# A change to a kernel

A Trainium2 kernel in Tile. Each change is traced through the code before it is run; then its result is given, and at the end why.

## The inputs

From the reference program:

~~~python
D_MODEL = 1024
BATCH = 1
SEQ = 512
DEPTH = 1
CTX_LEN = 256
GRID_W = 64
N_BRANCHES = 2
EPS = 1e-6
F32 = jnp.float32
DN_HEADS = 8
DN_DK = 128
DN_DV = 128
DN_CONV = 5
DN_CHUNK = 64
MLA_HEADS = 8
MLA_Q_RANK = 384
MLA_KV_RANK = 256
MLA_NOPE = 128
MLA_ROPE = 64
MLA_QK_DIM = MLA_NOPE + MLA_ROPE
MLA_V = 128
Q_BLOCK = 128
ROPE_BASE = 10000.0
N_EXPERTS = 16
EC_CAPACITY = 2
EXPERT_FF = 1408
DN_QKV_DIM = 2 * DN_HEADS * DN_DK + DN_HEADS * DN_DV
OFF_Z = DN_QKV_DIM
OFF_ALPHA = OFF_Z + DN_HEADS * DN_DV
OFF_BETA = OFF_ALPHA + 2 * DN_HEADS
OFF_CQ = OFF_BETA + 2 * DN_HEADS
OFF_CKV = OFF_CQ + MLA_Q_RANK
OFF_KROPE = OFF_CKV + MLA_KV_RANK
OFF_GATE = OFF_KROPE + MLA_ROPE
D_IN = OFF_GATE + N_BRANCHES * D_MODEL
IN_OFFSETS = (OFF_Z, OFF_ALPHA, OFF_BETA, OFF_CQ, OFF_CKV, OFF_KROPE, OFF_GATE)
kernel_name = "hybrid_deltanet_mla_ec_moe_dit_block"
_drawn_inputs = setup_inputs
def setup_inputs(seed: int = 0) -> dict:
    key = jax.random.key(seed)
    ks = jax.random.split(key, 26)
    d = D_MODEL
    nrm = lambda k, shape, scale: jax.random.normal(k, shape, F32) * scale
    gain = lambda k, n: 1.0 + 0.02 * jax.random.normal(k, (DEPTH, n), F32)
    dt = jnp.exp(jax.random.uniform(ks[10], (DEPTH, 2, DN_HEADS), F32, math.log(1e-3), math.log(1e-1)))
    return {
        'x': nrm(ks[0], (BATCH, SEQ, d), 1.0),
        'c': nrm(ks[1], (BATCH, d), 1.0),
        'ctx': nrm(ks[2], (BATCH, CTX_LEN, d), 1.0),
        'c_ctx': nrm(ks[3], (d,), 1.0),
        'ada_w': nrm(ks[4], (DEPTH, d, 6 * d), d ** -0.5),
        'ada_b': nrm(ks[5], (DEPTH, 6 * d), 0.02),
        'norm1_g': gain(ks[6], d),
        'norm2_g': gain(ks[7], d),
        'w_in': nrm(ks[8], (DEPTH, d, D_IN), d ** -0.5),
        'conv_w': nrm(ks[9], (DEPTH, DN_CONV, DN_QKV_DIM), DN_CONV ** -0.5),
        'a_log': jnp.log(jax.random.uniform(ks[11], (DEPTH, 2, DN_HEADS), F32, 1.0, 16.0)),
        'dt_bias': dt + jnp.log(-jnp.expm1(-dt)),
        'dn_norm_g': gain(ks[12], DN_DV),
        'w_out_a': nrm(ks[13], (DEPTH, DN_HEADS * DN_DV, d), (DN_HEADS * DN_DV) ** -0.5),
        'q_a_norm_g': gain(ks[14], MLA_Q_RANK),
        'w_uq': nrm(ks[15], (DEPTH, MLA_Q_RANK, MLA_HEADS * MLA_QK_DIM), MLA_Q_RANK ** -0.5),
        'kv_a_norm_g': gain(ks[16], MLA_KV_RANK),
        'w_ukv': nrm(ks[17], (DEPTH, MLA_KV_RANK, MLA_HEADS * (MLA_NOPE + MLA_V)), MLA_KV_RANK ** -0.5),
        'q_norm_g': gain(ks[18], MLA_QK_DIM),
        'k_norm_g': gain(ks[19], MLA_QK_DIM),
        'w_out_b': nrm(ks[20], (DEPTH, MLA_HEADS * MLA_V, d), (MLA_HEADS * MLA_V) ** -0.5),
        'w_o': nrm(ks[21], (DEPTH, d, d), d ** -0.5),
        'router_w': nrm(ks[22], (DEPTH, d, N_EXPERTS), d ** -0.5),
        'w_gate': nrm(ks[23], (DEPTH, N_EXPERTS, d, EXPERT_FF), d ** -0.5),
        'w_up': nrm(ks[24], (DEPTH, N_EXPERTS, d, EXPERT_FF), d ** -0.5),
        'w_down': nrm(ks[25], (DEPTH, N_EXPERTS, EXPERT_FF, d), EXPERT_FF ** -0.5),
    }
def setup_inputs(seed=0):
    import zlib
    import numpy as np
    out = dict(_drawn_inputs(seed))
    spreads = {}
    factors = {'norm1_g': 3.512,
     'norm2_g': 2.926,
     'dn_norm_g': 4.648,
     'q_a_norm_g': 8.0,
     'kv_a_norm_g': 8.0,
     'q_norm_g': 8.0,
     'k_norm_g': 8.0}
    for name, (base, spread) in spreads.items():
        noise = np.random.default_rng([zlib.crc32(name.encode()), seed]).standard_normal(out[name].shape)
        drawn = base * np.exp(spread * noise) if base else spread * noise
        out[name] = jnp.asarray(drawn.astype(out[name].dtype))
    for name, factor in factors.items():
        out[name] = (out[name] * factor).astype(out[name].dtype)
    return out
~~~

## The kernel

This version passes the check below. Parts that the changes do not touch are left out, as marked.

~~~python
import math
from contextlib import ExitStack
from itertools import chain
import numpy as np
import concourse.bass as bass
import concourse.tile as tile
from concourse import mybir
from concourse._compat import with_exitstack
F32 = mybir.dt.float32
F32R = mybir.dt.float32r
BF16 = mybir.dt.bfloat16
AF = mybir.ActivationFunctionType
OP = mybir.AluOpType
AX = mybir.AxisListType
PSUM = bass.MemoryType.PSUM
DRAM = bass.MemoryType.DRAM
P = 128
D = 1024
KT = 8
SEQ = 512
CTX = 256
TOK = SEQ + CTX
NH = 8
EPS = 1e-6
RANK_Q = 384
RANK_KV = 256
ROPE = 64
QKD = 192
NE = 16
CAP = 64
FF = 1408
C_Q, C_K, C_V, C_Z, C_AL, C_CQ, C_CKV, C_KR, C_GT = 0, 1024, 2048, 3072, 4096, 4128, 4512, 4768, 4832
PRM = dict(yh=2, ne=2, me=7, eb=5, xl=4, zr=3.5, ring=(3, 1, 2, 6, 7, 8, 0, 4, 5), d3=3, ma=1, s3=1, r3=1.5, p0=40, h0=41, jc=100, c1=5, c2=1, ql=7, ql2=1, xe='ddap', p2=1, pin=7, qb=1, sl=0, wb=2, da=3, rb=3, mf=0, wv=1, yl=14, ai=4, am=130, ph=112, pp=113, va=110, sc=120, ld=1.22, la=1.0, lm=1.44, cm=1.03, stop=0, seed=None, gc=(0, 0, 4, 16, 16), ch=3, hp=0, rk=20, rz=30, rc=40, rg=25, ra=45, aa=2, lat=1.0, zp=1, gpre=1, ahead=6, rgate=10)
STEP_F = [4, 5, 0, 1, 2, 3]
STEP_B = [5, 4, 3, 2, 1, 0]
_COLS = {}
# ... lines 37 to 69 left out
CONST = _const_array()
class _Job:
    def __init__(self, gen, after, lock):
        self.gen, self.after, self.need, self.guard = gen, list(after), lock, None
        self.done, self.ready, self.holds = False, 0.0, False
class _Emit:
    def __init__(self):
        self.jobs, self.clock, self.owner = [], 0.0, None
    def add(self, rank, gen, after=(), lock=False):
        j = _Job(gen, after, lock)
        j.rank = rank
        self.jobs.append(j)
        self.jobs.sort(key=lambda x: x.rank)
        return j
# ... lines 84 to 114 left out
    def until(self, *jobs):
        while any(not j.done for j in jobs):
            self.step()
def mm3(nc, out, wh, wl, xh, xl, first, last):
    nc.tensor.matmul(out, wh, xh, start=first, stop=False)
    nc.tensor.matmul(out, wh, xl, start=False, stop=False)
    nc.tensor.matmul(out, wl, xh, start=False, stop=last)
class _Pinned:
    def __init__(self, tc, engine):
        self._tc, self._e = tc, engine
    def __getattr__(self, name):
        f = getattr(self._e, name)
        return lambda *a, **kw: self._tc.keep_in_program_order(f(*a, **kw))
class _Together:
    def __init__(self, tc, engine):
        self._tc, self._e, self._first = tc, engine, True
    def __getattr__(self, name):
        f = getattr(self._e, name)
        def call(*a, **kw):
            if self._first:
                self._first = False
                return f(*a, **kw)
            with self._tc.high_priority():
                return self._tc.keep_in_program_order(f(*a, **kw))
        return call
@with_exitstack
def hybrid_block(ctx: ExitStack, tc: tile.TileContext, I, out, dbg=None):
    nc = tc.nc
    dbg = dbg or {}
    def tap(name, ap):
        if name in dbg:
            nc.sync.dma_start(dbg[name], ap)
    def opened(**kw):
        cm = tc.tile_pool(bufs=1, **kw)
        return cm.__enter__(), lambda: cm.__exit__(None, None, None)
    def kept(**kw):
        return ctx.enter_context(tc.tile_pool(bufs=1, **kw))
    LATE = dict(reuse_waits="tile")
    NCST = _COLS["cos"][0]
    cp = kept(name="cp")
    ce, ce_close = opened(name="ce")
    sm_cm = tc.tile_pool(name="sm", bufs=2)
    sm = sm_cm.__enter__()
    dr = kept(name="dr", space=DRAM)
    st_cm = tc.tile_pool(name="st", bufs=2)
    st = st_cm.__enter__()
# ... lines 161 to 164 left out
    def pmm(shape, name):
        return ps.tile(shape, F32, tag="mm", name=name, bufs=2)
    flip = [0]
    def ptr(shape, name):
        flip[0] ^= 1
        return ps.tile(shape, F32, tag=f"t{flip[0]}", name=name)
    def pdn(shape, name):
        return psd.tile(shape, F32, tag="dn", name=name, bufs=4)
    CUT = [0, _COLS["half"][1], _COLS["iota"][1], NCST]
    csts = [pool.tile([P, b - a], F32, name=f"cst{i}") for i, (pool, a, b) in enumerate(zip((cp, cp, ce), CUT, CUT[1:]))]
    nc.sync.dma_start(csts[0], I["cst"][:, 0:CUT[1]])
    def K(n):
        a, b = _COLS[n]
        i = sum(a >= c for c in CUT[1:])
        return csts[i][:, a - CUT[i]:b - CUT[i]]
    ident = K("ident")
    ya_d = [dr.tile([2 * P, SEQ], F32, name=f"ya_d{p}") for p in range(4)]
    yb_d = [dr.tile([2 * P, SEQ], F32, name=f"yb_d{p}") for p in range(4)]
    ma_d = dr.tile([D, SEQ], F32, name="ma_d")
    cq_d = dr.tile([RANK_Q, SEQ], F32, name="cq_d")
    ckv_d = dr.tile([RANK_KV, TOK], F32, name="ckv_d")
    gt_d = dr.tile([2 * D, SEQ], F32, name="gt_d")
    mod_d = dr.tile([2, D], F32, name="mod_d")
    def rsqrt(out_ap, in_ap, scale):
        nc.gpsimd.tensor_scalar(out_ap, in_ap, scale, EPS, op0=OP.mult, op1=OP.add)
        nh = K("nh")
        for _ in range(len(out_ap.shape) - 2):
            nh = nh.unsqueeze(2)
        nc.gpsimd.tensor_tensor(out_ap, out_ap, nh.to_broadcast(list(out_ap.shape)), op=OP.pow)
    cl = ce.tile([P, KT, 32], F32, name="cl")
# ... lines 195 to 198 left out
    abw = gp.tile([P, KT, 96], F32, name="abw")
    alv = gp.tile([P, 2, 16], F32, name="alv")
    vw, vw_close = opened(name="vw")
    vr, vr_close = opened(name="vr")
    VR = vr.tile([P, 2, P], F32, name="VR")
    xn = []
    for t in range(6):
        xt = vw.tile([P, D], F32, name=f"xt{t}")
# ... lines 207 to 210 left out
    VOFF = {}
# ... lines 212 to 222 left out
    ss0 = vr.tile([P, 6], F32, name="ss0")
    junk0 = st.tile([P, D], BF16, tag="whi", name="junk0")
    XT = vr.tile([P, KT, TOK], F32, name="XT")
    VT = cp.tile([P, row], F32, name="VT")
    CW = ce.tile([P, 120], F32, name="CW")
    V = lambda n: VT[:, VOFF[n][0]:VOFF[n][1]]
    CWv = CW.rearrange("p (t f) -> p t f", t=5)
    mods = {}
    def ada(q, raw_tile, banks, ahead):
        raws, pa = [], []
        def load(n):
            for k in range(len(raws), min(KT, n)):
                raw = raw_tile(f"aw{q}_{k}")
                nc.sync.dma_start(raw, I["ada_w"][0, k * P:(k + 1) * P, q * D:(q + 1) * D])
                raws.append(raw)
# ... lines 238 to 252 left out
        r = cp.tile([P, KT, 2], F32, name=f"mod{q}")
# ... lines 254 to 263 left out
        if q in (2, 5):
            pr = banks([KT, P], f"pr{q}")
            rc = ce.tile([P, KT], F32, name=f"rc{q}")
            nc.vector.tensor_copy(rc, r[:, :, 0])
            nc.tensor.transpose(pr, rc, ident)
            rr = ce.tile([KT, P], F32, name=f"rr{q}")
# ... lines 270 to 272 left out
    def load_split(src, kt, m, name, lo_eng=None, tiles=None):
        raw, wh, wl = tiles or (st.tile([P, kt, m], F32, tag="raw", name=f"raw_{name}", **RAW),
                                st.tile([P, kt, m], F32R, tag="whi", name=f"wh_{name}", **WB),
                                st.tile([P, kt, m], F32R, tag="wlo", name=f"wl_{name}", **WB))
        issued[name] = nc.sync.dma_start(raw, src).ins
        nc.scalar.activation(wh, raw, AF.Copy)
        (lo_eng or nc.vector).tensor_sub(wl, raw, wh.bitcast(F32))
        return wh, wl
    em = _Emit()
    em.tc = tc
    NB = 4
    TE, SE, VE, GP = (_Pinned(tc, e) for e in (nc.tensor, nc.scalar, nc.vector, nc.gpsimd))
    HT = [hp.tile([P, 2, 2, 2, SEQ], F32R, tag=f"h{i}", name=f"ht{i}") for i in range(2)]
    HT = [HT[i // 2][:, i % 2] for i in range(NB)]
    HC = hq.tile([P, 3, 2, 2, CTX], F32R, tag="V", name="hc0")
    HC = [HC[:, i] for i in range(3)] + [hq.tile([P, 2, 2, CTX], F32R, tag="QN", name="hc1")]
    hx = lambda k, l: HT[k // 2][:, k % 2, l]
    hc = lambda k, l: HC[k // 2][:, k % 2, l]
    SEG = ((slice(0, 512), 0), (slice(512, TOK), 1))
    md = ce.tile([P, NB, 2, 2, 2], F32, name="md")
    gs1 = ce.tile([P, NB, 2, 2], F32, name="gs1")
    FIRST = (("k0", C_K), ("q0", C_Q), ("v0", C_V), ("k1", C_K + P))
    first = {}
    aq, raws = [], []
    def load_block(i):
        a = vr.tile([P, 2, KT, 2 * P], F32, tag="aq", name=f"aq{i}", bufs=3)
        for l in (1, 0):
            nc.sync.dma_start(a[:, l], I["ada_w"][0, :, l * D + i * 256:l * D + i * 256 + 256].rearrange("(k p) c -> p k c", p=P))
        aq.append(a)
    def load_first(j):
        nm, c0 = FIRST[j]
        raw = st.tile([P, KT, P], F32, tag="raw", name=f"raw_{nm}")
        nc.sync.dma_start(raw, w_in[:, :, c0:c0 + P])
        raws.append(raw)
    def split_first(j):
        nm, _ = FIRST[j]
        if j < 2:
            w = [st.tile([P, KT, P], F32R, tag=("whi", "wlo")[l], name=f"wf{j}{l}") for l in range(2)]
        else:
            w = [vw.tile([P, KT, P], F32R, tag=f"xt{2 * j - 2 + l}", name=f"wf{j}{l}") for l in range(2)]
        SE.activation(w[0], raws[j], AF.Copy)
        GP.tensor_sub(w[1], raws[j], w[0].bitcast(F32))
        first[nm] = (w, pdn([P, 512], f"pl_{nm}"))
    def vectors():
        pt = ptr([P, 2, P], "ptv")
        TE.transpose(pt[:, 0, :row], VR[:row, 0, :], ident[:row, :row])
        TE.transpose(pt[:, 1, :120], VR[:120, 1, :], ident[:120, :120])
        VE.tensor_copy(VT, pt[:, 0, :row])
        VE.tensor_copy(CW, pt[:, 1, :120])
        SE.activation(cl[:, :, 0:2].rearrange("p k m -> p m k"),
                      VT[:, 0:16].rearrange("p (m k) -> p m k", k=KT), AF.Silu)
    def norm(t):
        SE.activation(junk0, xn[t], AF.Square, accum_out=ss0[:, t:t + 1])
        rsqrt(ss0[:, t:t + 1], ss0[:, t:t + 1], 1.0 / D)
        VE.tensor_scalar(xn[t], xn[t], ss0[:, t:t + 1], None, op0=OP.mult)
    def tokens(k):
        pl = (pmm if k in (4, 5) else pdn)([P, 512], f"pl{k}")
        for t in range(4):
            TE.transpose(pl[:, t * P:(t + 1) * P], xn[t][:, k * P:(k + 1) * P], ident)
        if k < 4:
            VE.tensor_copy(XT[:, k, 0:512], pl)
        else:
            SE.activation(XT[:, k, 0:512], pl, AF.Copy)
    def tokens_ctx(k):
        pc = ptr([P, 256], f"pcx{k}")
        for t in range(2):
            TE.transpose(pc[:, t * P:(t + 1) * P], xn[4 + t][:, k * P:(k + 1) * P], ident)
        SE.activation(XT[:, k, 512:], pc, AF.Copy)
    def modulate(i):
# ... lines 342 to 347 left out
        m = vw.tile([P, 512], F32, tag="ms", name=f"ms{i}", bufs=2)
# ... lines 349 to 362 left out
        for sl, j in SEG:
            if j:
                yield
            for kk in range(2):
                k, h = 2 * i + kk, (HC if j else HT)[i][:, kk]
                if j == 0:
                    ys[kk] = vw.tile([P, TOK], F32, tag=f"xt{kk}", name=f"hm{k}")
# ... lines 370 to 377 left out
    def begin(i, *names):
        for nm in names:
            w, pl = first[nm]
            for q, l in ((0, 0), (0, 1), (1, 0)):
                for k in (2 * i, 2 * i + 1):
                    TE.matmul(pl, w[q][:, k], hx(k, l), start=(k + q + l == 0), stop=(k == KT - 1 and q == 1))
# ... lines 384 to 441 left out
    abh = st.tile([P, KT, 96], F32R, tag="whi", name="abh")
    abl = st.tile([P, KT, 96], F32R, tag="wlo", name="abl")
    nc.scalar.activation(abh, abw, AF.Copy)
    nc.vector.tensor_sub(abl, abw, abh.bitcast(F32))
    def proj(c0, m, name, ctx_=False, w=None):
        pl = None
        if name in first:
# ... lines 449 to 464 left out
    cx, cx_close = opened(name="cx", side="right", **LATE)
    G3 = [P, 6, 16]
    ab = st.tile([P, 6, 96], F32, name="ab", bufs=1)
    beta = st.tile(G3, F32, name="beta", bufs=1)
    gg = st.tile(G3, F32, name="gg", bufs=1)
    eg = st.tile(G3, F32, name="eg", bufs=1)
    neg = st.tile(G3, F32, name="neg", bufs=1)
    aT = st.tile(G3, F32, name="aT", bufs=1)
    dss = st.tile(G3, F32, name="dss", bufs=1)
    def gates():
        pl, pc = yield from proj(0, 96, "ab", True, (abh, abl))
        abT = gp.tile([96, TOK], F32, name="abT")
# ... lines 477 to 479 left out
        for t0, t1 in ((0, 4), (4, 6)):
            p_ = ptr([P, 4, 96], f"pab{t0}")
            for t in range(t0, t1):
                nc.tensor.transpose(p_[:, t - t0, :], abT[:, t * P:(t + 1) * P], ident[:96, :96])
            nc.vector.tensor_copy(ab[:, t0:t1], p_[:, :t1 - t0])
        b3 = lambda ap: ap.unsqueeze(1).to_broadcast(G3)
        xg = gp.tile(G3, F32, name="xg")
        e = gp.tile(G3, F32, name="e")
        u = gp.tile(G3, F32, name="u")
        lnu = gp.tile(G3, F32, name="lnu")
        nc.vector.tensor_add(xg, ab[:, :, 0:16], b3(alv[:, 1]))
        nc.vector.tensor_scalar(u, xg, -1.0, None, op0=OP.mult)
        nc.vector.tensor_tensor(e, xg, u, op=OP.min)
        nc.scalar.activation(alv[:, 0], alv[:, 0], AF.Exp)
        nc.scalar.activation(e, e, AF.Exp)
        nc.scalar.activation(beta, ab[:, :, 16:32], AF.Exp, scale=-1.0)
        nc.vector.tensor_scalar(u, e, 1.0, None, op0=OP.add)
        nc.scalar.activation(lnu, u, AF.Ln)
        nc.vector.tensor_scalar(u, u, -1.0, None, op0=OP.add)
        z0 = gp.tile(G3, F32, name="z0")
# ... lines 500 to 504 left out
        nc.vector.tensor_mul(lnu, lnu, u)
        nc.vector.scalar_tensor_tensor(xg, xg, 0.0, lnu, op0=OP.max, op1=OP.add)
        nc.vector.scalar_tensor_tensor(xg, xg, -1.0, b3(alv[:, 0]), op0=OP.mult, op1=OP.mult)
        nc.vector.tensor_scalar(beta, beta, 1.0, None, op0=OP.add)
        nc.vector.reciprocal(beta, beta)
        yield 0.5, 8, None
        pg = ptr([P, 4, 6, 16], "pg")
        for i, (mf, mb) in enumerate((("ut", "lt"), ("utc", "ltc"), ("sf", "sb"))):
            nc.tensor.matmul(pg[:, i, :, 0:8], K(mf), xg[:, :, 0:8], start=True, stop=True)
            nc.tensor.matmul(pg[:, i, :, 8:16], K(mb), xg[:, :, 8:16], start=True, stop=True)
        nc.tensor.matmul(pg[:, 3], K("ones"), xg, start=True, stop=True)
        dsc = gp.tile(G3, F32, name="dsc")
        nc.vector.tensor_scalar(gg[:, :, 0:8], pg[:, 1, :, 0:8], -1.0, None, op0=OP.mult)
        nc.vector.tensor_copy(gg[:, :, 8:16], pg[:, 1, :, 8:16])
        nc.scalar.activation(eg, pg[:, 0], AF.Exp)
        nc.scalar.activation(dsc, pg[:, 2], AF.Exp)
        nc.scalar.activation(aT, pg[:, 3], AF.Exp)
        nc.vector.tensor_scalar(neg, eg, -1.0, None, op0=OP.mult)
        nc.vector.tensor_mul(dsc[:, :, 0:8], dsc[:, :, 0:8], beta[:, :, 0:8])
        for s in range(6):
            nc.gpsimd.tensor_copy(dss[:, s, 0:8], dsc[:, STEP_F[s], 0:8])
            nc.gpsimd.tensor_copy(dss[:, s, 8:16], dsc[:, STEP_B[s], 8:16])
        yield 0.6, 0, None
        tap("gg", gg)
        tap("eg", eg)
        tap("beta", beta)
    junk = st.tile([P, QKD], BF16, name="junk", bufs=1)
    def conv(pl, pc, ft, y, name):
        n_ = TOK if pc is not None else SEQ
        x = cx.tile([P, TOK], F32, tag="cx", name=f"cx_{name}", bufs=3)
# ... lines 535 to 538 left out
        for src, o, n in segs:
            nc.scalar.activation(y[:, o:o + n], src, AF.Copy, scale=w(2))
            for j in (0, 1, 3, 4):
                a, b = max(0, 2 - j), min(n, n + 2 - j)
                nc.vector.scalar_tensor_tensor(y[:, o + a:o + b], x[:, o + a + j - 2:o + b + j - 2], w(j),
                                               y[:, o + a:o + b], op0=OP.mult, op1=OP.add)
        nc.scalar.activation(y[:, :n_], y[:, :n_], AF.Silu)
    def to_tokens(y, nt, name):
        for t0 in range(0, nt, 4):
            n = min(4, nt - t0)
            p_ = ptr([P, 4, P], f"ptn_{name}{t0}")
            for t in range(n):
                nc.tensor.transpose(p_[:, t], y[:, (t0 + t) * P:(t0 + t + 1) * P], ident)
            yield p_, t0, n
    def power(out_ap, in_ap, which):
        c = K(which)
        for _ in range(len(out_ap.shape) - 2):
            c = c.unsqueeze(2)
        nc.gpsimd.tensor_tensor(out_ap, in_ap, c.to_broadcast(list(out_ap.shape)), op=OP.pow)
    QK, QV, Z = {}, {}, {}
    NK, SK, RQ = {}, {}, {}
    def pair_tiles(p):
        if p in QK:
            return
        pool = dp if p % 2 else dq
        QK[p] = pool.tile([P, 2, 2, TOK], F32, tag="qk", name=f"qk{p}")
        QV[p] = pool.tile([P, 2, SEQ + TOK], F32, tag="qv", name=f"qv{p}")
        NK[p] = sm.tile([P, 6, 2], F32, tag="nk", name=f"nk{p}")
        SK[p] = sm.tile([P, 6, 2], F32, tag="sk", name=f"sk{p}")
        RQ[p] = sm.tile([P, 4, 2], F32, tag="rq_", name=f"rq_{p}")
# ... lines 569 to 583 left out
    def head_q(h):
# ... lines 585 to 591 left out
        for p_, t0, m in to_tokens(qT, 4, f"q{h}"):
            for t in range(m):
                nc.scalar.activation(junk[:, 0:P], p_[:, t], AF.Square, accum_out=r[:, t0 + t:t0 + t + 1])
        nc.gpsimd.tensor_scalar(r, r, float(P), EPS * P, op0=OP.mult, op1=OP.add)
        power(r, r, "nh")
        yield 0.5, 1, None
    def head_v(h):
        p, a = divmod(h, 2)
        pair_tiles(p)
        y = cx.tile([P, TOK], F32, tag="cy", name=f"cy{h}", bufs=1)
        pl, pc = yield from proj(C_V + h * P, P, f"v{h}", True)
        conv(pl, pc, 16 + h, y, f"v{h}")
        yield 0, 8, "-"
        vt = QV[p][:, a, 512:].rearrange("p (t d) -> p t d", d=P)
        for p_, t0, m in to_tokens(y, 6, f"v{h}"):
            nc.vector.tensor_mul(vt[:, t0:t0 + m], p_[:, :m],
                                 SK[p][:, t0:t0 + m, a:a + 1].to_broadcast([P, m, P]))
        yield 0.7, 1, None
    def head_z(h):
        p, a = divmod(h, 2)
        Z[h] = dp.tile([P, SEQ], F32, tag="z", name=f"z{h}", bufs=2)
        pl, _ = yield from proj(C_Z + h * P, P, f"z{h}")
        nc.scalar.activation(Z[h], pl, AF.Silu)
        yield 0, 1, "-"
    def spill(c0, dst, i, nm, ctx_=False):
        pl, pc = yield from proj(c0 + i * P, P, f"{nm}{i}", ctx_)
        f = cx.tile([P, TOK], F32, tag="cx", name=f"f{nm}{i}", bufs=3) if ctx_ or not late else \
            late[0].tile([P, SEQ], F32, tag="f", name=f"f{nm}{i}", bufs=4)
        nc.scalar.activation(f[:, :SEQ], pl, AF.Copy)
        if ctx_:
            nc.scalar.activation(f[:, SEQ:], pc, AF.Copy)
        nc.sync.dma_start(dst[i * P:(i + 1) * P, :], f[:, :TOK if ctx_ else SEQ])
        yield 0, 1, "-"
    late, DN, held = [], {}, []
    def prepare(p):
        qk, qv = QK[p], QV[p]
        if p < 3:
            W = kv.tile([P, 24, P], F32, tag="V", name=f"W{p}")
            A = kv.tile([P, 16, P], F32, tag="A", name=f"A{p}")
            A = [A[:, 0:8], A[:, 8:16]]
        else:
            W = hq.tile([P, 24, P], F32, tag="V", name=f"W{p}")
            A = [hq.tile([P, 8, P], F32, tag="QN", name=f"A{p}0"),
                 late[0].tile([P, 8, P], F32, tag="A", name=f"A{p}1")]
        kT = lambda a, t: qk[:, a, 0, t * P:(t + 1) * P]
        kt = lambda a, t: qk[:, a, 1, t * P:(t + 1) * P]
        qT = lambda a, t: qv[:, a, t * P:(t + 1) * P]
        hb = slice(2 * p, 2 * p + 2)
        ik = sm.tile([P, 6, 2], F32, tag="ik", name=f"ik{p}")
        bp = sm.tile([P, 6, 2, 2], F32, tag="bp", name=f"bp{p}")
        dsp = sm.tile([P, 6, 2], F32, tag="dsp", name=f"dsp{p}")
        nc.vector.reciprocal(ik, NK[p])
        nc.gpsimd.tensor_mul(bp, beta.rearrange("p t (d h) -> p t d h", d=2)[:, :, :, hb],
                             ik.unsqueeze(2).to_broadcast([P, 6, 2, 2]))
        nc.gpsimd.tensor_mul(dsp[:, 0:2], dss[:, 0:2, hb], ik[:, 4:6])
        nc.gpsimd.tensor_mul(dsp[:, 2:6], dss[:, 2:6, hb], ik[:, 0:4])
        def decay(t):
            lat = t < 4
            GH = pdn([P, 4, P], f"GH{p}{t}")
            for a in range(2):
                nc.tensor.matmul(GH[:, a], kT(a, t), kT(a, t), start=True, stop=True)
                if lat:
                    nc.tensor.matmul(GH[:, 2 + a], kT(a, t), qT(a, t), start=True, stop=True)
            gr = pdn([P, 4, P], f"gr{p}{t}")
            Dm = kv.tile([P, 4, P], F32, tag="D", name=f"D{p}{t}", bufs=2)
            col = lambda m: (m // 2) * 8 + 2 * p + m % 2
            run = _Together(tc, nc.tensor)
            run.matmul(gr, ones_b[:, 0], far.unsqueeze(1).to_broadcast([P, 4, P]), start=True, stop=False)
            for m in range(4):
                run.matmul(gr[:, m], gg[:, t, col(m):col(m) + 1].to_broadcast([P, P]), ident, start=False, stop=(m == 3))
            for m in range(4):
                nc.scalar.activation(Dm[:, m], gr[:, m], AF.Exp, bias=gg[:, t, col(m):col(m) + 1], scale=-1.0)
            return GH, Dm
        def use(t, GH, Dm):
            lat = t < 4
            sf, sb = STEP_F.index(t), STEP_B.index(t)
            if lat:
                pD = pdn([P, 2, P], f"pD{p}{t}")
                for a in range(2):
                    nc.tensor.transpose(pD[:, a], Dm[:, 2 + a], ident)
            for m in range(4):
                dirn, a = divmod(m, 2)
                s = sb if dirn else sf
                nc.vector.scalar_tensor_tensor(W[:, s * 4 + m], GH[:, a], bp[:, t, dirn, a:a + 1], Dm[:, m],
                                               op0=OP.mult, op1=OP.mult)
            if lat:
                Dp = dp.tile([P, 2, P], F32, tag="Dp", name=f"Dp{p}{t}")
                nc.scalar.activation(Dp, pD, AF.Copy)
                mf, mb = (sf - 2) * 4, (sb - 2) * 4 + 2
                nc.vector.tensor_mul(A[mf // 8][:, mf % 8:mf % 8 + 2], GH[:, 2:4], Dm[:, 0:2])
                nc.vector.tensor_mul(A[mb // 8][:, mb % 8:mb % 8 + 2], GH[:, 2:4], Dp)
        pend = []
# ... lines 684 to 693 left out
    def copied(dst, src):
        turn[0] ^= 1
        if turn[0]:
            nc.vector.tensor_copy(dst, src)
        else:
            nc.scalar.activation(dst, src, AF.Copy)
    def inverse(p):
        W, A, bp, _ = DN[p]
        inv = dp.tile([P, 3, 32, 32], F32, tag="inv", name=f"inv{p}")
        E = kv.tile([P, 24, 64], F32, tag="E", name=f"E{p}")
        Dg, R, X = inv[:, 0], inv[:, 1], inv[:, 2]
        nc.gpsimd.memset(Dg[:, :, 24:32], 0.0)
        for b in range(4):
            q = slice(32 * b, 32 * b + 32)
            dst = Dg[q, :, 0:24].rearrange("p i m -> p m i")
            if b == 0:
# ... lines 710 to 715 left out
        for j in range(31):
            n = 31 - j
            tmp = dp.tile([P, 272], F32, tag="tmp", name=f"tmp{p}{j}", bufs=2)
# ... lines 719 to 724 left out
        VX = inv[:, 0].rearrange("p i m -> p (i m)").rearrange("p (m i) -> p m i", i=32)
        XR = inv[:, 1].rearrange("p i m -> p (i m)").rearrange("p (m i) -> p m i", i=32)
# ... lines 727 to 733 left out
        Y1 = inv[:, 2].rearrange("p i j -> p (i j)")[:, 0:768].rearrange("p (m c) -> p m c", c=32)
        blk = lambda b: slice(32 * b, 32 * b + 32)
        fq = lambda b: slice(32 * (b % 2), 32 * (b % 2) + 32)
        pYs = {m0: pdn([P, 12, 32], f"pY{p}{m0}") for m0 in (0, 12)}
        run = _Together(tc, nc.tensor)
        for m in range(24):
            for h in range(2):
                b0, b1 = blk(2 * h), blk(2 * h + 1)
                run.matmul(pYs[m // 12 * 12][b1, m % 12], W[b0, m, b1], XR[b0, m, :], start=True, stop=True)
        for m0 in (0, 12):
            for h in range(2):
# ... lines 745 to 760 left out
        run = _Together(tc, nc.tensor)
# ... lines 762 to 782 left out
        run = _Together(tc, nc.tensor)
# ... lines 784 to 792 left out
        run = _Together(tc, nc.tensor)
# ... lines 794 to 812 left out
        if p == 3:
            A1 = dp.tile([P, 8, P], F32, tag="inv", name="A31")
# ... lines 815 to 817 left out
    def scan(p):
# ... lines 819 to 824 left out
        O = dp.tile([P, 4, 2, P], F32, tag="O", name=f"O{p}")
        S = [None, None]
        T = lambda tag, nm, bufs=2: dp.tile([P, 2, P], F32, tag=tag, name=nm, bufs=bufs)
        for s in range(6):
# ... lines 829 to 855 left out
            for d in range(2):
# ... lines 857 to 859 left out
                if s < 5:
                    vn2[d] = T("vn2", f"vn2{p}{s}{d}")
                    dv = dss[:, s, c0[d]:c0[d] + 2] if d else dsp[:, s]
                    nc.vector.tensor_mul(vn2[d], pv[d], dv.unsqueeze(2).to_broadcast([P, 2, P]))
                if lat:
                    vn[d] = T("vn", f"vn{p}{s}{d}")
                    if d == 0:
                        for a in range(2):
                            nc.scalar.activation(vn[d][:, a], pv[d][:, a], AF.Copy,
                                                 scale=bp[:, tt[d], 0, a:a + 1])
                    else:
                        nc.scalar.activation(vn[d], pv[d], AF.Copy)
            yield 1.0, 0.8, None
            if s < 5:
                for d in range(2):
                    pkv = pdn([P, 2, P], f"kv{p}{s}{d}")
                    for a in range(2):
                        nc.tensor.matmul(pkv[:, a], kt(a, tt[d]), vn2[d][:, a], start=True, stop=True)
# ... lines 878 to 880 left out
                    else:
                        for a in range(2):
                            nc.vector.scalar_tensor_tensor(Sn[:, a], S[d][:, a], aT[:, tt[d], c0[d] + a:c0[d] + a + 1],
                                                           pkv[:, a], op0=OP.mult, op1=OP.add)
                    S[d] = Sn
            if lat:
# ... lines 887 to 898 left out
    def finish(p, zjobs):
        O = DN[p]
        tap(f"O{p}", O)
        r = sm.tile([P, 4, 2], F32, name=f"ro{p}", tag="ro")
# ... lines 903 to 909 left out
        yield 0, 8, None
        nc.vector.tensor_mul(O, O, r.unsqueeze(3).to_broadcast([P, 4, 2, P]))
        yield 0, 4, None
        while not all(j.done for j in zjobs):
            yield 0, 0.5, None
        for a in range(2):
            h = 2 * p + a
            py = pdn([P, 512], f"py{p}{a}")
            for t in range(4):
                nc.tensor.transpose(py[:, t * P:(t + 1) * P], O[:, t, a], ident)
            nc.vector.scalar_tensor_tensor(Z[h], py, V("dn_norm_g"), Z[h], op0=OP.mult, op1=OP.mult)
            nc.sync.dma_start(ya_d[p][a * P:(a + 1) * P, :], Z[h])
        yield 0.9, 0, None
    seq, A_jobs, zj, dn, dp_, dd, sc = [], {}, {}, {}, {}, {}, {}
    def add_heads(p, after=()):
        A_jobs[p] = []
        for h in (2 * p, 2 * p + 1):
            for f in (head_k, head_q, head_v):
                j = em.add(PRM['rk'] + p, f(h), after=list(after) + seq[-PRM['ch']:len(seq) - PRM['ch'] + 1], lock=True)
                seq.append(j)
                A_jobs[p].append(j)
# ... lines 931 to 934 left out
    gp_close()
    kv, kv_close = opened(name="kv", **LATE)
    dp, dp_close = opened(name="dp", **LATE)
    ones_b = cp.tile([P, 2, P], BF16, name="ones_b")
    nc.vector.tensor_copy(ones_b[:, 0], K("ut"))
    nc.vector.tensor_copy(ones_b[:, 1], K("ones"))
    far = kv.tile([P, P], BF16, name="far")
    nc.vector.memset(far, 0.0)
    nc.vector.tensor_scalar(far[:, 0:P - 1], ident[:, 1:P], 1e30, None, op0=OP.mult)
# ... lines 944 to 946 left out
    def raw4(n):
        rot[0] += 1
        return st.tile([P, D], F32, tag=("raw", "whi", "wlo")[rot[0] % 3], name=n)
# ... lines 950 to 963 left out
    def add_ada(qs, rank, after):
        for q in qs:
            aj.append(em.add(rank, ada(q, raw4, pmm, PRM['ahead']), after=after + aj[-1:], lock=True))
            aj[-1].guard = lambda: held
# ... lines 968 to 980 left out
    cqs = ml.tile([P, 3, 2, SEQ], F32R, name="cqs")
    ckvs = ml.tile([P, 2, 2, TOK], F32R, name="ckvs")
    trig = kv.tile([P, 2, 4, ROPE], F32, tag="D", name="trig", bufs=2)
    vecs = kv.tile([P, 4 * P], F32, tag="D", name="vecs", bufs=2)
    gq, gk, mq, rkv, sspe, rkv2 = (vecs[:, a:b] for a, b in zip((0, 192, 384, 388, 394, 400), (192, 384, 388, 394, 400, 406)))
    ke = kv.tile([P, 2048], F32, tag="A", name="ke")
# ... lines 987 to 989 left out
    def rope(eng, x, tmp, rep, outs):
        s5 = sinT.rearrange("p t (a b f) -> p t a b f", a=2, b=2)
        x6 = x.rearrange("p t h (a b f) -> p t h a b f", a=2, b=2)
        t6 = tmp.rearrange("p t h (a b f) -> p t h a b f", a=2, b=2)
        for b in range(2):
            for a_ in range(2):
                eng.tensor_mul(t6[:, :, :, a_, b], x6[:, :, :, a_, 1 - b],
                               s5[:, :, a_, b].unsqueeze(2).to_broadcast([P, 4, rep, 16]))
        eng.tensor_mul(x, x, cosT.unsqueeze(2).to_broadcast([P, 4, rep, ROPE]))
        for o in outs:
            eng.tensor_add(o, x, tmp)
    w_uq = I["w_uq"][0].rearrange("(k p) c -> p k c", p=P)
    w_ukv = I["w_ukv"][0].rearrange("(k p) c -> p k c", p=P)
    WQ, WKV = {}, {}
    def load_wq(p):
        WQ[p] = early[0] if p == 1 else (at if p % 2 else ml).tile([P, 2, 3, 384], F32R, tag="u", name=f"wq{p}")
        for k0, n in ((0, 2), (2, 1)):
            raw = st.tile([P, n, 384], F32, tag="raw", name=f"wqr{p}{k0}")
            nc.sync.dma_start(raw, w_uq[:, k0:k0 + n, p * 384:(p + 1) * 384])
            nc.scalar.activation(WQ[p][:, 0, k0:k0 + n], raw, AF.Copy)
            nc.gpsimd.tensor_sub(WQ[p][:, 1, k0:k0 + n], raw, WQ[p][:, 0, k0:k0 + n].bitcast(F32))
    def load_wkv(p):
        WKV[p] = load_split(w_ukv[:, :, p * 512:(p + 1) * 512], 2, 512, f"ukv{p}")
        held.append(p)
    def compressed():
        rawq = ml.tile([P, 2304], F32, tag="u", name="crawq")[:, 0:1536].rearrange("p (k t) -> p k t", k=3)
        rawk = kv.tile([P, 2, TOK], F32, tag="E", name="crawk")
        sq = ke[:, 0:1536]
        U = kv.tile([P, 24, P], F32, tag="V", name="U_").rearrange("p a t -> p (a t)")
# ... lines 1019 to 1032 left out
        for nm, raw, sq, n, nt, dst, gn, sums in (("q", rawq, sq.rearrange("p (k t) -> p k t", k=3), 3, 4, cqs, "q_a_norm_g", mq),
                                                  ("k", rawk, sq.rearrange("p (k t) -> p k t", k=2), 2, 6, ckvs, "kv_a_norm_g", rkv)):
# ... lines 1035 to 1056 left out
    def split_evac(src, hi, lo):
        nc.scalar.activation(hi, src, AF.Copy)
        nc.vector.tensor_sub(lo, src, hi.bitcast(F32))
    hold = []
    QN_, KN_, VT_, RK_, U_, RQN = {}, {}, {}, {}, {}, {}
    HD, PM = {}, {}
    def prep_q(p):
# ... lines 1064 to 1066 left out
        W_ = WQ[p]
        qn = qno if p % 2 else kv.tile([P, 4, 2, QKD], F32, tag="E", name=f"qn{p}")
        rq = sm.tile([P, 2, 4, 2], F32, tag="rq", name=f"rq{p}")
# ... lines 1070 to 1083 left out
        U = pool.tile([P, 2304], F32, tag="u", name=f"U{p}")
# ... lines 1085 to 1090 left out
    def prep_kv(p):
# ... lines 1092 to 1095 left out
        Vt = (hq if p % 2 else kv).tile([P, 6, 2, 2, P], F32R, tag="V", name=f"V{p}")
        rk = sm.tile([P, 6, 2], F32, tag="rk", name=f"rk{p}")
# ... lines 1098 to 1117 left out
        rkn = sm.tile([P, 6, 2], F32, tag="rkn", name=f"rkn{p}")
# ... lines 1119 to 1123 left out
    def prep_head(h):
# ... lines 1125 to 1128 left out
        if not HD:
            hold.append(hp.tile([P, 4096], F32R, tag="h0", name="kq"))
        kq = hold[0]
        QN = (at if h % 2 else hq).tile([P, 2, SEQ], F32R, tag="QN", name=f"QN{h}")
        QA = kq[:, 3072 + h % 2 * 512:3584 + h % 2 * 512]
        if h % 2:
            KN = at.tile([P, 2, TOK], F32R, tag="KN", name=f"KN{h}")
            KA = at.tile([P, TOK], F32R, tag="KA", name=f"KA{h}")
            KL = early[3]
        else:
            KN, KA, KL = kq[:, 0:1536].rearrange("p (l t) -> p l t", l=2), kq[:, 1536:2304], kq[:, 2304:3072]
# ... lines 1140 to 1169 left out
    def scores(h):
        QN, QA, KN, KA, KL = HD[h]
        Pm = early[1][h] if h < 2 else at.tile([P, 4, TOK], F32, tag="Pm", name=f"Pm{h}", bufs=2)
        for t in range(4):
            q_ = slice(t * P, (t + 1) * P)
            mx = sm.tile([P, 4], F32, tag="mx", name=f"mx{h}{t}", bufs=4)
            s_ = pss.tile([P, 2, 512], F32, tag="S", name=f"pS{h}{t}", bufs=2)
# ... lines 1177 to 1193 left out
    def values(h):
        p, a = divmod(h, 2)
        Pm, Vt = PM[h], VT_[p]
        po = ps.tile([P, SEQ], F32, tag="t1", name=f"po{h}")
        prev = None
        for kt_ in range(7):
            if kt_ < 6:
                p_ = ps.tile([P, SEQ], F32, tag="t0", name=f"pPT{h}{kt_}")
                for t in range(4):
                    nc.tensor.transpose(p_[:, t * P:(t + 1) * P], Pm[:, t, kt_ * P:(kt_ + 1) * P], ident)
                PT = at.tile([P, 2, SEQ], F32R, tag="PT", name=f"PT{h}{kt_}", bufs=2) if h or kt_ > 1 else early[2][kt_]
# ... lines 1205 to 1217 left out
    def add_pair(p):
        prev = [jh[2 * p - 3]] if p > 1 else [jc]
        jq[p] = em.add(PRM['pp'] if p else PRM['p0'], prep_q(p), after=prev)
        jkv[p] = em.add(PRM['pp'] if p else PRM['p0'], prep_kv(p), after=prev + ([jv[2 * p - 3]] if p > 1 else []))
    def add_prep(h):
        p = h // 2
        jh[h] = em.add(PRM['ph'] if h else PRM['h0'], prep_head(h), after=[jq[p], jkv[p]] + ([js[h - 2]] if h > 1 else []) +
                       ([jh[h - 1]] if h % 2 else []), lock=True)
    def add_att(h):
        js[h] = em.add(PRM['sc'], scores(h), after=[jh[h]] + ([js[h - 1]] if h else []) + ([jv[h - 2]] if h > 1 else []))
        jv[h] = em.add(PRM['va'], values(h), after=[js[h]] + ([jv[h - 1]] if h else []))
    add_pair(0)
    em.until(*zj[3])
    odd = hp.tile([P, 4096], F32, tag="h1", name="odd")
# ... lines 1232 to 1239 left out
    early = [at.tile([P, 2, 3, 384], F32R, tag="u", name="wq1"),
             [at.tile([P, 4, TOK], F32, tag="Pm", name=f"Pm{h}", bufs=2) for h in range(2)],
             [at.tile([P, 2, SEQ], F32R, tag="PT", name=f"PT0{k}", bufs=2) for k in range(2)],
             at.tile([P, TOK], F32R, name="KLo")]
# ... lines 1244 to 1259 left out
    def load_y(tiles, src, nm):
        for k in range(4):
            raw = st.tile([P, 2, SEQ], F32, tag="raw", name=f"yraw{nm}{k}", **RAW)
            nc.sync.dma_start(raw, src[k].rearrange("(k p) t -> p k t", p=P))
            y = tiles[k]
            nc.scalar.activation(y[:, :, 0], raw, AF.Copy)
            (nc.gpsimd if k % 2 or nm == "b" else nc.vector).tensor_sub(y[:, :, 1], raw, y[:, :, 0].bitcast(F32))
            yield 0, PRM["yl"] if nm == "b" else 1, None
    def gates_of(i, nm, dt):
        if i:
            gm = room[0].tile([P, 3, SEQ], F32, tag=("yo", "hd")[dt // PRM["yh"] % 2], name=f"gr{nm}{dt}", bufs=2)
            gr = gm[:, 0]
        else:
            if not gra:
                gra.append(hq.tile([P, 2, SEQ], F32, tag="QN", name="gra"))
# ... lines 1275 to 1282 left out
    QB = (nc.scalar, nc.sync, nc.gpsimd)[PRM["qb"]]
    def branch(i, nm, Y, dt, gr):
        if not PRM["sl"]:
            nc.scalar.activation(gr, gr, AF.Sigmoid)
# ... lines 1287 to 1299 left out
    def out_a(Y):
        for dt in range(KT):
            if dt >= PRM["eb"] and room and len(early_b) < PRM['ne']:
                early_b.append(gates_of(1, "b", len(early_b)))
            gr, _ = gates_of(0, "a", dt)
            pa = yield from branch(0, "a", Y, dt, gr)
            nc.vector.tensor_mul(gr, pa, gr)
            nc.sync.dma_start(ma_d[dt * P:(dt + 1) * P, :], gr)
            yield 0, 0, None
    Ya = [ya.tile([P, 2, 2, SEQ], F32R, name=f"Ya{k}") for k in range(4)]
# ... lines 1310 to 1323 left out
    st_cm = tc.tile_pool(name="st3", bufs=2, **LATE)
    st = st_cm.__enter__()
    RAW["bufs"] = PRM["rb"]
    WB["bufs"] = PRM["wb"]
    Yb = [b.tile([P, 4, 2, SEQ], F32R, tag="big", name=f"Yb{i}") for i, b in enumerate((big, bg1))]
# ... lines 1329 to 1334 left out
    xm = [xp.tile([P, D], F32, name=f"xm{t}") for t in range(4)]
    m5 = xp.tile([P, 512], F32, name="m5")
    mo, mo_close = opened(name="mo", side="right", **LATE)
    MG = mo.tile([P, KT, 2, SEQ], F32R, name="MG")
    mod2 = mo.tile([P, D], F32, name="mod2")
    gr_p, gr_close = opened(name="grq", side="right", **LATE)
    rw = gr_p.tile([P, KT, NE], F32, name="rw")
    rwz = gr_p.tile([P, KT, 32], F32, name="rwz")
    rb = gr_p.tile([P, NE, KT], F32, name="rb")
    rs = gr_p.tile([P, NE], F32, name="rs")
    def late_loads():
        nc.scalar.dma_start(mod2, mod_d[0:1, :].to_broadcast([P, D]))
        for t in range(4):
            nc.scalar.dma_start(xm[t], I["x"][0, t * P:(t + 1) * P, :])
        for h in range(2):
            nc.scalar.dma_start(m5[64 * h:64 * h + 64], mod_d[1:2, h * 512:(h + 1) * 512].to_broadcast([64, 512]))
# ... lines 1351 to 1364 left out
    def load_wo(n, W_):
        for k in range(0, KT, 2):
            raw = st.tile([P, 2, 512], F32, tag="raw", name=f"woraw{n}{k}", **RAW)
            issued[f"woraw{n}{k}"] = nc.sync.dma_start(raw, I["w_o"][0, k * P:(k + 2) * P, n * 512:(n + 1) * 512].rearrange("(k p) t -> p k t", p=P)).ins
            if PRM['mf']:
                nc.gpsimd.tensor_mul(raw, raw, mod2[:, n * 512:(n + 1) * 512].unsqueeze(1).to_broadcast([P, 2, 512]))
            w2 = W_[k // 2]
            nc.scalar.activation(w2[:, :, 0], raw, AF.Copy)
            (nc.gpsimd if k % 4 else nc.vector).tensor_sub(w2[:, :, 1], raw, w2[:, :, 0].bitcast(F32))
            yield 0, 3, None
    WO0 = wx.tile([P, KT, 2, 512], F32R, tag="wx", name="WO0")
    WO = {0: [WO0[:, 2 * k:2 * k + 2] for k in range(4)]}
# ... lines 1377 to 1379 left out
    WO1 = [b.tile([P, 4, 2, 512], F32R, tag="big", name=f"WO1{i}") for i, b in enumerate((big, bg1))]
# ... lines 1381 to 1383 left out
    gs2 = xp.tile([P, KT], F32, name="gs2")
# ... lines 1385 to 1393 left out
    lb = xp.tile([P, NE], F32, name="lb")
    nc.vector.tensor_copy(lb, plb)
    nc.vector.tensor_mul(rwz[:, :, 0:NE], rw, gs2.unsqueeze(2).to_broadcast([P, KT, NE]))
    r2 = xp.tile([P, 5], F32, name="r2")
    m8 = xp.tile([NE, 8], F32, name="m8")
    m1 = xp.tile([P, 4], F32, name="m1")
    s1 = xp.tile([P, 4], F32, name="s1")
    nlg = xp.tile([P, 4, NE], F32, name="nlg")
    aff = xp.tile([P, 4, NE], F32, name="aff")
    slot = xp.tile([P, 4, NE], F32, name="slot")
    psr, psr_close = opened(name="psr", space=PSUM, **LATE)
    pa = psr.tile([NE, SEQ], F32, name="paT")
    cand = ex.tile([NE, CAP + 2 * P], F32, tag="og", name="cand")
    ident_b = xp.tile([NE, NE], BF16, name="ident_b")
    nc.vector.tensor_copy(ident_b, ident[:NE, :NE])
    def top(src, work, dst):
        for r in range(CAP // 8):
            best = dst[:, 8 * r:8 * r + 8] if dst is not None else m8
            nc.vector.max(best, src)
            if r < CAP // 8 - 1:
                nc.vector.match_replace(work, best, src, -1.0)
            src = work
    for n in range(2):
        if n:
            X2 = wx.tile([P, 4, 2, D], F32R, tag="wx", name="X2")
        for t in range(4):
            for c0, w in ((0, 256), (256, 256)) if n and t == 3 else ((0, 512),):
# ... lines 1421 to 1428 left out
                else:
                    tm = gr_p.tile([P, 512], F32, tag="gr", name=f"tm{n}{t}{c0}", bufs=2)
# ... lines 1431 to 1434 left out
            xT = gr_p.tile([P, KT, P], F32, tag="xT", name=f"xT{t}", bufs=2)
            x_ = gr_p.tile([P, D], F32, tag="x2", name=f"x2{t}")
# ... lines 1437 to 1453 left out
            zq = gr_p.tile([P, P], F32, tag="zq", name=f"zq{t}", bufs=2)
# ... lines 1455 to 1471 left out
            elif PRM["xe"][t] == "p":
                xn = gr_p.tile([P, D], F32, tag="x2", name=f"xn{t}")
                nc.gpsimd.tensor_scalar(xn, xm[t], r2[:, ts_], None, op0=OP.mult)
                nc.gpsimd.tensor_sub(X2[:, t, 1], xn, X2[:, t, 0].bitcast(F32))
            elif PRM["xe"][t] == "a":
                xn = gr_p.tile([P, D], F32, tag="x2", name=f"xn{t}")
# ... lines 1478 to 1491 left out
    GE = 4
    GW = GE * CAP
    XE = big.tile([P, 2, KT, GW], F32, tag="big", name="XE")
    OH = rp.tile([P, 4, GE, CAP], F32R, name="OH")
# ... lines 1496 to 1498 left out
    ge = ex.tile([NE, 2, SEQ], BF16, tag="og", name="ge")
# ... lines 1500 to 1505 left out
    mk = xp.tile([P, 2, 4, NE], BF16, name="mk")
# ... lines 1507 to 1519 left out
    ps3 = ctx.enter_context(tc.tile_pool(name="ps3", bufs=1, space=PSUM, reuse_waits="tile"))
    pe = lambda shape, tag, name, bufs=2: ps3.tile(shape, F32, tag=tag, name=name, bufs=bufs)
# ... lines 1522 to 1540 left out
    ring0 = {k: k[0].tile([P, 3072], F32, tag=k[1], name=f"ring_{k[1]}") for k in ring}
    ring = [ring[i] for i in PRM["ring"]]
    npc = [0]
    def piece(m, name):
        slot_ = ring[npc[0] % len(ring)]
        npc[0] += 1
        w = ring0.pop(slot_, None)
        if w is None:
            w = slot_[0].tile([P, 3072], F32, tag=slot_[1], name=name)
        return w.rearrange("p (k f) -> p k f", k=3) if m == D else w[:, :2 * FF].rearrange("p (k f) -> p k f", k=2)
    halves = {}
    for k, tag in ((0, "hd"), (1, "hd"), (6, "yo"), (7, "yo")):
        halves[k] = ex.tile([P, FF], F32, tag=tag, name=f"w_gate0_{k}", bufs=2)
# ... lines 1554 to 1556 left out
    FA = 768
    ga = chain.from_iterable(gather(g) for g in range(4))
    GSTEP = {(0, "w_gate", 2): 2, (0, "w_gate", 4): 2}
    GSTEP.update({(e, "w_gate", k0): 1 for e in (1, 2, 4, 5, 8, 9) for k0 in (0, 4)})
    CH = ((0, 320), (320, 448))
    ys_ = []
    for e in range(NE):
        pg = [pe([P, 448], "g", f"pg{e}{c}") for c in range(2)]
# ... lines 1565 to 1585 left out
        og = ex.tile([P, 4, 2, CAP], F32, tag="og", name=f"og{e}")
# ... lines 1587 to 1592 left out
        yo = ex.tile([P, 3, 512], F32R, tag="yo", name=f"yo{e}", bufs=2)
        oT = yo[:, 2].rearrange("p (t s) -> p t s", t=4)
        nc.vector.tensor_scalar(oT, p_, 0.0, None, op0=OP.is_gt)
        gs = ex.tile([P, 1], F32, tag="gs", name=f"gs{e}", bufs=2)
        nc.vector.reduce_sum(gs, p_.rearrange("p t s -> p (t s)"), axis=AX.X)
        hh = ex.tile([P, 2, FA], F32, tag="hd", name=f"hd{e}", bufs=2)
# ... lines 1599 to 1647 left out
_INS = ["x", "c", "ctx", "c_ctx", "ada_w", "ada_b", "norm1_g", "norm2_g", "w_in", "conv_w", "a_log", "dt_bias",
        "dn_norm_g", "w_out_a", "q_a_norm_g", "w_uq", "kv_a_norm_g", "w_ukv", "q_norm_g", "k_norm_g", "w_out_b",
        "w_o", "router_w", "w_gate", "w_up", "w_down"]
def kernel(**inputs):
# ... lines 1652 to 1657 left out
    for n, a in given.items():
        arrays[f"in_{n}_dram"] = a
        aps[n] = nc.dram_tensor(f"in_{n}_dram", a.shape, mybir.dt.from_np(a.dtype), kind="ExternalInput").ap()
    out = nc.dram_tensor("out_0_dram", (1, SEQ, D), F32, kind="ExternalOutput").ap()
# ... lines 1662 to 1666 left out
~~~

## The check

Each version is built for the chip and then run in the instruction-level simulator with its race detector on. The run must end, and the outputs must be finite and agree with the reference within bounds. A version can fail by a data race, a semaphore race, a deadlock, NaN or inf, wrong values, a read of memory that it has not written, or a refusal by the build. The simulator fills memory that was never written with NaN and refuses most reads of bytes that still belong to an earlier tile. Tile gives a tile its slot at its first write; tiles of one tag take their slots in the order in which the code first writes them, while other ready work may be reordered; a deadlock over slots is found when the kernel is built. The race detector takes semaphore waits and drains, with what follows from them, as order. Queue order serves between TensorE's matmuls and transposes, except in the row-tile case below; on another engine it does not order a compute instruction's write after an earlier compute instruction's read, whatever the distance. It also counts as data races, when nothing orders them, two engines on one PSUM bank and 32-partition quadrant, reads included; two matmuls from different row tiles of one tiling mode into one bank and quadrant; and two Pool instructions in which different Q7 cores both read or both write the same 16 partitions, the cores being counted from each operand's start partition. A wait on an engine's compute instruction covers its earlier compute instructions. Most reads of SBUF or PSUM bytes last written under another tensor's name are refused, padding included.

## Change 1, to the kernel above

~~~diff
--- before.py
+++ after.py
@@ -655,12 +655,12 @@
             gr = pdn([P, 4, P], f"gr{p}{t}")
             Dm = kv.tile([P, 4, P], F32, tag="D", name=f"D{p}{t}", bufs=2)
             col = lambda m: (m // 2) * 8 + 2 * p + m % 2
-            run = _Together(tc, nc.tensor)
-            run.matmul(gr, ones_b[:, 0], far.unsqueeze(1).to_broadcast([P, 4, P]), start=True, stop=False)
             for m in range(4):
-                run.matmul(gr[:, m], gg[:, t, col(m):col(m) + 1].to_broadcast([P, P]), ident, start=False, stop=(m == 3))
+                nc.tensor.transpose(gr[:, m], gg[:, t, col(m):col(m) + 1].to_broadcast([P, P]), ident)
             for m in range(4):
                 nc.scalar.activation(Dm[:, m], gr[:, m], AF.Exp, bias=gg[:, t, col(m):col(m) + 1], scale=-1.0)
+            nc.gpsimd.affine_select(Dm, Dm, pattern=[[0, 4], [1, P]], base=0, channel_multiplier=-1,
+                                    compare_op=OP.is_ge, fill=0.0)
             return GH, Dm
         def use(t, GH, Dm):
             lat = t < 4
@@ -938,9 +938,6 @@
     ones_b = cp.tile([P, 2, P], BF16, name="ones_b")
     nc.vector.tensor_copy(ones_b[:, 0], K("ut"))
     nc.vector.tensor_copy(ones_b[:, 1], K("ones"))
-    far = kv.tile([P, P], BF16, name="far")
-    nc.vector.memset(far, 0.0)
-    nc.vector.tensor_scalar(far[:, 0:P - 1], ident[:, 1:P], 1e30, None, op0=OP.mult)
     fills = [em.add(PRM['rc'], spill(C_CQ, cq_d, i, "cq"), lock=True) for i in range(3)]
     fills += [em.add(PRM['rc'] + 1, spill(C_CKV, ckv_d, i, "ckv", True), lock=True) for i in range(2)]
     rot = [0]
~~~

### Trace

1. The hunks.
- Hunk 1 removes the `_Together` group in `decay`: the `ones_b[:, 0]` × `far` matmul and four accumulating matmuls. Four `nc.tensor.transpose` calls into `gr[:, m]` replace it (PSUM, tag "dn", bufs=4, [128, 4, 128] fp32).
- Hunk 1 also adds a GpSimd `affine_select` in place on `Dm` (SBUF, pool kv, tag "D", bufs=2), after the four Exp activations.
- Hunk 2 removes `far` (pool kv, 256 bytes per partition) and its two VectorE writes.

2. What did `far` do? `far[k, j] = 1e30 * ident[k, j+1]`, nonzero only at k = j+1. The removed matmul gave `gr[i, m, j] = ut[j+1, i] * 1e30`. With `ut` upper triangular including the diagonal, that is 1e30 where i > j. The activation computes `exp(-gr + gg[i])`, so those entries became exp(-1e30) = 0. The mask acted before Exp. `_const_array` is left out, so the shape of `ut` is inferred from its name.

3. Does the new mask cover the same triangle? The pattern `[[0, 4], [1, P]]` with `channel_multiplier=-1` and `base=0` gives j − i, and `is_ge` keeps j ≥ i and fills 0.0 elsewhere. Row 0 keeps all 128 columns, row 64 keeps 64..127, and row 127 keeps column 127. The zeroed part is i > j, matching step 2.

4. Do the transposes give the same data? The operand is `in[k, i] = gg[k, t, col(m)]`. The old product gave `out[i, j] = gg[j]`, and the transpose gives `out[i, j] = in[j, i] = gg[j]`. The same step-0 fp32 operand fed TensorE before, and both operands are fp32 in SBUF. For p=0, `col` gives 0, 1, 8, 9, and for p=3 it gives 6, 7, 14, 15, all below 16.

5. Do four transposes in one bank clash? `gr` is 4·128·4 = 2048 bytes, one bank. Each transpose overwrites its own 512 bytes. The Trainium skill, "PSUM — Partial Sum Buffer", states that `first_mm` clears bits and leaves data, so transposes packed in one bank are safe when nothing accumulates. All four slices are written before their Exp reads, and Tile serializes TensorE and ScalarE on the bank.

6. Are the new GpSimd accesses ordered and legal? `Dm` is in SBUF, which GpSimd can reach. Tile orders it after the four activations and before the readers in `use`: `transpose(pD[:, a], Dm[:, 2 + a], ident)`, the `scalar_tensor_tensor` into `W`, and the `tensor_mul` into `A`. Within `prepare`, its Pool neighbours are the `tensor_mul`s on `bp` and `dsp` and the next `affine_select` on the other "D" slot. All start at partition 0, so each core keeps its own 16 partitions. Slot counts are unchanged. Whether the builder accepts this four-by-128 pattern, the Trainium skill does not say; the counts 4 and 128 match `Dm`.

7. What goes with the removed block? The program-order pins kept the accumulation group together, and no group remains. `ones_b` is still written. No printed line uses `far` elsewhere.

8. What does Exp now see where i > j? The argument is `gg[i] − gg[j]` with no 1e30. `xg` is `−softplus(alpha + dt_bias) · exp(a_log)`, never positive. `gg` is a matmul of `xg` with `utc` or `ltc` over the 128 tokens of a tile, negated for the forward heads. For the passing kernel to be finite, the kept triangle holds decays with argument ≤ 0. The argument is antisymmetric in i and j, so the other triangle holds the same magnitudes with positive sign.

9. How large? fp32 exp overflows above about 88.7. `norm1_g` is scaled by 3.512 and `w_in` has unit gain, so alpha has a standard deviation of about 3.5, or more after modulation. `dt_bias` lies between about −6.9 and −2.3. With bias −4.6 and deviation 3.5, the mean softplus is near 0.2, and with bias −2.3 it is near 0.6. `exp(a_log)` is uniform in 1..16. A middle head decays about 8 · 0.2 = 1.6 per token, or 205 over 128 tokens and 102 over 64. Among 16 head-directions and six tiles, overflow is practically certain, and it is likely already in pair p=0.

10. What does the inf do? The Exp activation writes +inf into the lower triangle of `Dm`. `affine_select` is a select with a fill and not a multiply, so it replaces those entries with 0.0 before any consumer reads them, and no inf·0 arises. The final outputs could therefore be finite and right. The inf still exists in SBUF as the activation's output and is read as GpSimd's input, which is an inf on the way.

11. Weighing. No race, slot cycle or unwritten read was found. A build refusal of the broadcast transpose or the select is possible but unsupported by the printed lines. The overflow in step 9 depends on the data and occurs on every schedule. A pass needs the run to tolerate the transient inf until `affine_select` clears it. The forecast is a stop on the non-finite Exp output in `Dm`, with a pass as the second most likely outcome.

Verdict before the run: it produces NaN or inf (chance of passing: 33 in 100).

### Result

The version produced NaN or inf.

~~~text
NonfiniteError: dt.float32@gr04_1074_set:[[512, 128], [1, 128]]_acted has 940 nonfinite elements, 5.7373046875%
~~~

## Trying a fix

Steps 8 to 10 found this: the message's `gr04`, `[128, 128]` with 940 nonfinite elements (5.737% of 16384), is one slice of `gr` for p=0, t=4 through Exp. The exponent must be bounded before Exp; selecting afterwards is too late.

~~~diff
--- before.py
+++ after.py
@@ -659,5 +659,6 @@
                 nc.tensor.transpose(gr[:, m], gg[:, t, col(m):col(m) + 1].to_broadcast([P, P]), ident)
             for m in range(4):
-                nc.scalar.activation(Dm[:, m], gr[:, m], AF.Exp, bias=gg[:, t, col(m):col(m) + 1], scale=-1.0)
+                nc.vector.tensor_scalar(Dm[:, m], gr[:, m], gg[:, t, col(m):col(m) + 1], None, op0=OP.max)
+                nc.scalar.activation(Dm[:, m], Dm[:, m], AF.Exp, bias=gg[:, t, col(m):col(m) + 1], scale=-1.0)
             nc.gpsimd.affine_select(Dm, Dm, pattern=[[0, 4], [1, P]], base=0, channel_multiplier=-1,
                                     compare_op=OP.is_ge, fill=0.0)
~~~

With `max(gr, gg[i])` the exponent is at most 0, so Exp stays within 0 to 1. Where j ≥ i the sums already give a nonpositive exponent, apart from rounding, so decays stay as they were and `affine_select` zeroes the rest. No tile is added, and Tile orders VectorE, ScalarE and GpSimd on `Dm`. The remaining risks are the direction of the select, which the first stop may have hidden, and a changed schedule around the "dn" slots. Chance of passing: 82 in 100.

The patched version passed the check.

The run confirms that bounding the exponent before Exp is enough for this check, with the transposes and `affine_select` kept; the patched version was not run on a chip. The patch cures the overflow. It adds four VectorE instructions per `decay` call, each between a transpose and its Exp. That the kept triangle is unchanged apart from rounding rests on left-out constants and was shown only within the bounds. No printed line needs the same mending.

## Why change 1 failed

A non-finite activation result stops the run, whatever overwrites it later; the message shows that rule. Before the change, the 1e30 that the `far` matmul added where i > j turned those entries to 0 within Exp. On a chip `fill=0.0` would likely replace them before `use` reads `Dm`, so likely only the checker objects.

The trace in hindsight. Step 8 decided it, with the size estimate of step 9. One figure in step 9 is off: "with bias −2.3 it is near 0.6" recounts to about 0.7, which only strengthens the overflow. Step 2 inferred the shape of `ut` from its name, and step 8 inferred the signs from the passing kernel, because `_const_array` is left out. Step 6 listed Pool neighbours without the left-out job order. The first run settles that the build accepts the broadcast transpose and the select pattern, that the overflow occurs in pair p=0, and that the transient inf of step 10 is not tolerated. The pass of the patched version bears out the direction of the select in step 3.

To carry over. When a change moves a triangular mask from before an Exp to after it, work out the sign and size of the Exp argument in the masked half against the fp32 limit near 88.7. In this check a later fill does not excuse an inf in the activation's result.
